# A change to a kernel

A Trainium2 kernel in raw Bass. Each change is traced through the code before it is run; then its result is given, and at the end why.

## The inputs

From the reference program:

~~~python
D_MODEL = 1024
BATCH = 1
SEQ = 256
DEPTH = 2
N_MIXERS = 2
RET_QK_DIM = 256
RET_HEADS = D_MODEL // RET_QK_DIM
RET_V_DIM = 2 * RET_QK_DIM
RET_QK = RET_HEADS * RET_QK_DIM
RET_V = RET_HEADS * RET_V_DIM
RET_CHUNK = 128
ROPE_BASE = 10000.0
DILATED_PAIRS = ((128, 1), (512, 4), (2048, 16))
ATT_GROUPS = 3
ATT_HEAD_DIM = 64
ATT_HEADS = D_MODEL // ATT_HEAD_DIM
ATT_GROUP_W = ATT_HEADS * ATT_HEAD_DIM
BAND_BLOCK = 128
NUM_BUCKETS = 32
MAX_DISTANCE = 2048
D_FF = ((8 * D_MODEL + 3 * 256 - 1) // (3 * 256)) * 256
DEEPNORM_ALPHA = (2 * DEPTH) ** 0.25
DEEPNORM_BETA = (8 * DEPTH) ** -0.25
LN_EPS = 1e-5
GN_EPS = 1e-5
D_MIX = D_MODEL
ATT_HEADS_2 = 8
ATT_HD = 64
D_ATT = ATT_HEADS_2 * ATT_HD
D_CONV = 256
CONV_GROUPS = 4
CONV_K = 31
D_RNN = 256
RNN_BLOCKS = 4
RNN_BD = D_RNN // RNN_BLOCKS
RNN_CONV_K = 4
RG_C = 8.0
Q_BLOCK = 128
EPS = 1e-6
Q0, Q1 = 0, D_ATT
K0, K1 = Q1, Q1 + D_ATT
V0, V1 = K1, K1 + D_ATT
F0, F1 = V1, V1 + ATT_HEADS_2
R0, R1 = C1, C1 + D_RNN
def setup_inputs(seed=0):
    out = dict(first_inputs(seed))
    for name, value in second_inputs(seed + 1).items():
        if name != "x":
            out[name + "_2"] = value
    return out
def setup_inputs(seed=0):
    import zlib
    import numpy as np
    out = dict(_drawn_inputs(seed))
    spreads = {}
    factors = {'rel_bias': 2.99,
     'norm1_g_2': 4.299,
     'conv_dw_b_2': 11.632,
     'conv_ln_g_2': 42.876,
     'conv_ln_b_2': 44.051,
     'rg_conv_b_2': 2.8,
     'rg_b_r_2': 24.07,
     'rg_b_i_2': 8.0,
     'norm2_g_2': 29.693,
     'final_g_2': 35.296}
    for name, (base, spread) in spreads.items():
        noise = np.random.default_rng([zlib.crc32(name.encode()), seed]).standard_normal(out[name].shape)
        drawn = base * np.exp(spread * noise) if base else spread * noise
        out[name] = __import__('jax').numpy.asarray(drawn.astype(out[name].dtype))
    for name, factor in factors.items():
        out[name] = (out[name] * factor).astype(out[name].dtype)
    return out
~~~

## The kernel

This version passes the check below. Parts that the changes do not touch are left out, as marked.

~~~python
from contextlib import ExitStack
import numpy as np
import concourse.bass as bass
from concourse import mybir
F32 = mybir.dt.float32
F32R = mybir.dt.float32r
U32 = mybir.dt.uint32
ACT = mybir.ActivationFunctionType
ALU = mybir.AluOpType
AX = mybir.AxisListType.X
P = 128
T = 256
D = 1024
DB = D // P
TILE = 1024
NC_T = T // P
RH, RQ, RV = 4, 256, 512
# ... lines 18 to 38 left out
U_PICK, U_FREE = 56, 64
U_STEPS = 64
# ... lines 41 to 51 left out
R_ROT, R_COS, R_SIN, R_D = 0, 128, 640, 1152
NRET = 1152 + RH * 384
NATT = G3 * 384 + G3 * AH
V_LNG, V_LNB, V_N1, V_N2, V_FIN = 0, 32, 64, 80, 96
V_CW, V_CB, V_CG, V_CN, V_RW, V_RB, V_BR, V_BI, V_LAM, V_BF, V_EPS1, V_EPS2 = \
    104, 228, 232, 236, 240, 256, 260, 264, 268, 272, 274, 275
NVEC = 276
def build(nc, stream, x_in, consts, ret_c, att_c, vecs, rg_w, keys, scratch, out):
    with ExitStack() as ctx:
        def sb(name, cols, dt=F32):
            return ctx.enter_context(nc.sbuf_tensor(name, [P, *cols], dt))
# ... lines 63 to 69 stand in the diff
        wl = [sb(f"wl{i}", [DB, P], F32R) for i in range(2)]
        mh, ml = sb("mh", [4, T], F32R), sb("ml", [4, T], F32R)
# ... lines 72 to 78 stand in the diff
        unused = picks[:, 2239:2240]
        ps = ctx.enter_context(nc.psum_tensor("ps", [P, 8, 512], F32))
        ps_a, ps_t, ps_x = ps[:, 0:4, :], ps[:, 4:6, :], ps[:, 6:8, :]
        acc = ps_a.rearrange("p a (b t) -> p (a b) t", b=2)
        def ar(off, *shape):
            n = int(np.prod(shape))
            v = arena[:, off:off + n]
            if len(shape) == 2:
                v = v.rearrange("p (a b) -> p a b", a=shape[0])
            elif len(shape) == 3:
# ... lines 89 to 94 left out
        iota, iota16 = cst[:, C_IOTA:C_IOTA + P], cst[:, C_I16:C_I16 + 16]
        zc, squares = ar(0, NC_T, D), ar(2048, D)
        ln_rows = ar(3072, 2, D)
        by_rstd, nst = ar(5120, NC_T, P), ar(5376, NC_T, 8)
# ... lines 99 to 101 left out
        acc_rows = ps_a.rearrange("p (c h) n -> p c h n", c=NC_T)
        xr_halves = xr[:, :, :].rearrange("p c (h n) -> p c h n", h=2)
        zT = [ps[:, bank, at:at + T] for bank, at in
              ((0, 0), (1, 0), (2, 0), (3, 0), (6, 0), (7, 0), (0, T), (1, T))]
        norm_rows = nc.dram_tensor("norm_rows", (104, P), F32, kind="Internal").ap()
        rc = ar(8192, NRET)
        qk, vt, sg = ar(12288, 16, T), ar(16384, NC_T, RH * RV), ar(20480, RVB, T)
# ... lines 109 to 112 left out
        aq, ak, av = ar(8192, 24, T), ar(14336, 24, T), ar(20480, NC_T, G3 * D)
# ... lines 114 to 120 left out
        q2, k2, v2 = ar(8192, 4, T), ar(9216, 4, T), ar(10240, NC_T, 512)
# ... lines 122 to 133 left out
        sc = ar(28672, NC_T * H2, 2, P)
        def pick_part(off, *shape):
            n = int(np.prod(shape))
            names = " ".join("abcd"[:len(shape)])
            return picks[:, off:off + n].rearrange(f"p ({names}) -> p {names}",
                                                   **dict(zip("abcd", shape)))
        cur, best = pick_part(1152, 2, 2, P), pick_part(1664, 2, 2, P)
        cand, cand2 = pick_part(1152, 2, 16, 16), pick_part(1664, 2, 256)
        hot = mh[:, 0:2, :].rearrange("p h (a b) -> p h a b", a=16)
        hot_out, hot = hot, hot.bitcast(F32)
        ee, ge = pick_part(0, 2, NC_T * H2, 16), pick_part(512, NC_T * H2, 16)
        tv, tf, ti = pick_part(768, 2, 2, 16), pick_part(832, 2, 2, 16), pick_part(896, 2, 2, 16).bitcast(U32)
        sv, ci = pick_part(960, 2, 16), pick_part(992, 2, 16).bitcast(U32)
        cr, crf = pick_part(1024, 2, 2, 16).bitcast(U32), pick_part(1088, 2, 2, 16)
# ... lines 148 to 155 stand in the diff
        w_hi, w_lo, mm_done, evac = sem("w_hi"), sem("w_lo"), sem("mm_done"), sem("evac")
        m_hi, m_lo = sem("m_hi"), sem("m_lo")
        const_in, x_in_s, retc_in, attc_in = sem("const_in"), sem("x_in"), sem("retc_in"), sem("attc_in")
        x_turned, x_hi, x_lo = sem("x_turned"), sem("x_hi"), sem("x_lo")
        v_turned, v_copied = sem("values_turned"), sem("values_copied")
        dve_step, act_step = sem("dve_step"), sem("act_step")
        n_acc0, n_mixed, n_row, n_mu, n_zc, n_std, n_by, n_turned, n_hi, n_lo, n_up = (
            sem(f"norm_{s}") for s in "first_chunk mixed_rows residual mean centred std diagonal turned "
            "hi lo updated".split())
        rows_in_vec, rows_copied, rows_stored, ln_in = (
            sem(f"norm_rows_{s}") for s in "turned copied stored loaded".split())
        rope_mm, rope_done = sem("rope_mm"), sem("rope_done")
        r_s, r_sd, r_y, r_yc, r_mean, r_cen, r_sq, r_var, r_std, r_out = (
            sem(f"ret_{s}") for s in "scores decayed y y_copied mean centred squares var std out".split())
        f_mid = sem("ffn_mid")
        b_vec, b_vecc, b_store = sem("bias_vec"), sem("bias_vec_copied"), sem("bias_stored")
        b_in = [sem(f"bias_in{n}") for n in range(4)]
        a_shared = sem("att_scores_bank_shared")
        a_s, a_b, a_m1, a_m, a_e, a_p, a_t, a_tc, a_o, a_oc, a_hi, a_lo = (
            sem(f"att_{s}") for s in "scores biased max1 max exp probs turned turned_copied out out_copied hi lo".split())
        z_done, cum_done = sem("forget_z"), sem("forget_cum")
        z_abs, z_ln = sem("forget_abs"), sem("forget_ln")
        cv_y, cv_mean, cv_cen, cv_sq, cv_var, cv_std, cv_n, cv_o = (
            sem(f"conv_{s}") for s in "y mean centred squares var std normed out".split())
        bd_in, xc_done, rg_mm, rg_sig, rg_la, rg_exp, rg_m2, rg_mult, rg_o = (
            sem(s) for s in "bd_in rnn_x rnn_mm rnn_sigmoid rnn_log_a rnn_exp rnn_m2 rnn_mult rnn_out".split())
        sp_abs, sp_exp = sem("rate_abs"), sem("rate_exp")
        mask_in, rows_in = sem("mask_rounded"), sem("head_rows_in")
        cv_hi, cv_lo, rg_hi, rg_lo = sem("conv_hi"), sem("conv_lo"), sem("rnn_hi"), sem("rnn_lo")
        k_in, p_s, p_sc, pick_step, p_exp, p_e, p_t, p_tc = (
            sem(s) for s in "keys_in peer_scores peer_scores_copied peer_pick_step peer_exp "
# ... lines 187 to 192 stand in the diff
        NORMS = [("ln", "acc", V_LNG, V_LNB), ("ln", "acc", V_LNG + 8, V_LNB + 8),
                 ("ln", "mix", V_LNG + 16, V_LNB + 16), ("ln", "acc", V_LNG + 24, V_LNB + 24),
                 ("rms", None, V_N1, None), ("rms", "mix", V_N2, None),
                 ("rms", "acc", V_N1 + 8, None), ("rms", "mix", V_N2 + 8, None),
                 ("rms", "acc", V_FIN, None)]
        split_before = [8 * sum(j not in (3, 8) for j in range(k)) for k in range(10)]
        ln_before = [sum(m == "ln" for m, *_ in NORMS[:k]) for k in range(10)]
        acc_before = [sum(src == "acc" for _, src, _, _ in NORMS[:k]) for k in range(10)]
        row_before = [2 * sum(src is not None for _, src, _, _ in NORMS[:k]) for k in range(10)]
        mix_before = [8 * sum(src == "mix" for _, src, _, _ in NORMS[:k]) for k in range(10)]
# ... lines 203 to 230 left out
        def _(pool):
            pool.dma_start(cst[:, :], consts).then_inc(const_in, 16)
            pool.dma_start(vec[:, :], vecs).then_inc(const_in, 16)
            pool.dma_start(xr[:, :, :], x_in.rearrange("(c p) d -> p c d", p=P)).then_inc(x_in_s, 16)
            pool.wait_ge(x_turned, 1)
            pool.dma_start(rc, ret_c).then_inc(retc_in, 16)
            def gains(k):
                pool.dma_start(ln_rows, bass.AP(norm_rows.tensor, 8 * k * P, [[0, P], [32 * P, 2], [1, D]])) \
# ... lines 239 to 252 left out
                if h >= 4:
                    pool.wait_ge(a_b, h - 3)
                pool.dma_start(bs[:, h % 4, :, :], bass.AP(
                    scratch.tensor, h * 384, [[1, P], [AH * 384, G3], [1, T]])).then_inc(b_in[h % 4], 16)
            pool.wait_ge(n_up, 4)
            pool.wait_ge(a_b, AH)
            gains(2)
            pool.wait_ge(n_up, 6)
            gains(3)
            for k in range(2):
                pool.wait_ge(n_lo, split_before[5 + 2 * k])
# ... lines 264 to 269 stand in the diff
                pool.wait_ge(o_ready, c + 1)
                pool.dma_start(out[c * P:(c + 1) * P, :], o_rows[:, c, :]).then_inc(o_stored, 16)
            pool.wait_ge(o_stored, 32)
        @block.scalar
        def _(act):
            A = nc.scalar.activation
            steps = [0]
            def link(ins):
                steps[0] = steps[0] + 1
                ins.then_inc(act_step, 1)
                act.wait_ge(act_step, steps[0])
            def hi(b, i=None, body=0):
# ... lines 282 to 287 left out
                A(wh[b % 2][:, :, :], raw[:, b % 4, :].rearrange("p (a b) -> p a b", a=DB), ACT.Copy) \
                    .then_inc(w_hi, 1)
            def evacuate(g, e, dst, func=ACT.Copy, i=None, body=0, ebody=0, scale=1.0, bias=None,
                         src=None, rows=P, back=False):
                n = 0 if i is None else i
                act.wait_ge(mm_done, g + 1 + n * body)
                src = ps_t[0:rows, e % 2, 0:T] if src is None else src
                if back:
                    src = src.rearrange("p (c t) -> p c t", c=NC_T)[:, :, ::-1]
                    dst = dst.rearrange("p (c t) -> p c t", c=NC_T)
                kw = {} if bias is None else {"bias": bias}
                A(dst, src, func, scale=scale, **kw).then_inc(evac, 1)
            def run(g0, e0, count, dst, **kw):
                func = kw.get("func", ACT.Copy)
                with act.Fori(0, count // 4) as i:
                    if func != ACT.Copy:
                        A(unused, ones[:, 0:1], func)
                    for j in range(4):
                        hi(g0 + j + 2, i, 4)
                        evacuate(g0 + j, e0 + j, dst(i * 4 + j), i=i, body=4, **kw)
# ... lines 308 to 314 left out
            def pair_hi(src, u, i=None, step=0, tile=0, body=0):
# ... lines 316 to 319 left out
                A(mh[:, s:s + 2, :], src, ACT.Copy).then_inc(m_hi, 1)
# ... lines 321 to 327 left out
            def norm(k, nxt=None):
                kind, source, gain, bias = NORMS[k]
                eps = V_EPS1 if kind == "ln" else V_EPS2
                A(unused, ones[:, 0:1], ACT.Sqrt)
                for c in range(NC_T):
                    if kind == "ln":
# ... lines 334 to 338 left out
                    centre = {"bias": nst[:, c, 1:2]} if kind == "ln" else {}
                    link(A(squares, xr[:, c, :], ACT.Square, accum_out=nst[:, c, 2:3], **centre))
                    A(nst[:, c, 3:4], nst[:, c, 2:3], ACT.Sqrt, bias=vec[:, eps:eps + 1], scale=1.0 / D) \
# ... lines 342 to 346 left out
                for b in range(DB):
                    act.wait_ge(n_turned, split_before[k] + b + 1)
                    if kind == "ln":
                        A(xh[:, b, :], zT[b], ACT.Identity, bias=vec[:, bias + b:bias + b + 1]).then_inc(n_hi, 1)
                    else:
                        A(xh[:, b, :], zT[b], ACT.Copy, scale=vec[:, gain + b:gain + b + 1]).then_inc(n_hi, 1)
# ... lines 353 to 356 left out
            A(spw[:, 2, :], spw[:, 1, :], ACT.Exp, scale=-1.0).then_inc(sp_exp, 1)
            act.wait_ge(x_turned, 1)
            for g in range(4):
                A(xh[:, 2 * g:2 * g + 2, :], acc[:, 2 * g:2 * g + 2, :], ACT.Copy).then_inc(x_hi, 1)
            act.wait_ge(rows_in_vec, 1)
            A(vec_rows[0:104, :], ps_x[0:104, 0, 0:P], ACT.Copy).then_inc(rows_copied, 1)
# ... lines 363 to 365 left out
            def ret_copy(h):
                act.wait_ge(r_y, h + 1)
                b0 = 4 * (h % 2)
                A(ry[:, 4 * h:4 * h + 4, :], acc[:, b0:b0 + 4, :], ACT.Copy).then_inc(r_yc, 1)
            ret_copy(0)
            ret_copy(1)
            for h in range(RH):
# ... lines 373 to 377 left out
                A(rstat[:, h % 2, 0, :], ps_t[:, 1, 0:T], ACT.Sqrt, bias=vec[:, V_EPS1:V_EPS1 + 1],
                  scale=1.0 / RV).then_inc(r_std, 1)
# ... lines 380 to 392 left out
            def ffn(k):
                name = f"ffn{k}"
                g0, e0, u0 = START[name], EV[name], PAIR[name]
                def a_tiles(g, e, u, i=None):
                    for j in range(4):
                        hi(g + j + 2, i, 12)
                        dst = (fg if j < 2 else fu)[:, u % 2, (j % 2) * T:(j % 2 + 1) * T]
                        evacuate(g + j, e + j, dst, ACT.Silu if j < 2 else ACT.Copy, i=i, body=12)
# ... lines 401 to 417 left out
            run(g0, e0, 8, lambda n: one(aq, n), scale=HD ** -0.5, back=True)
            act.wait_ge(b_vec, 1)
            for g in range(G3):
                A(bv[0:AH, g, :], ps_a[0:AH, g, 0:384], ACT.Copy).then_inc(b_vecc, 1)
            run(g0 + 8, e0 + 8, 16, lambda n: one(aq[:, 8:24, :], n), scale=HD ** -0.5, back=True)
# ... lines 423 to 433 left out
            def turned(h):
                dst = turned_at[h % 2]
                act.wait_ge(a_t, h + 1)
                A(dst[:, 0:512], ps[:, 5, :], ACT.Copy).then_inc(a_tc, 1)
                A(dst[:, 512:1024], ps[:, 6, :], ACT.Copy).then_inc(a_tc, 1)
                A(dst[:, 1024:1152], ps[:, 7, 0:P], ACT.Copy).then_inc(a_tc, 1)
            def outs(p):
                act.wait_ge(a_o, 2 * p + 2)
                A(ao[:, p, :].rearrange("p (c t) -> p c t", c=NC_T),
                  ps[:, 7, T:2 * T].rearrange("p (c t) -> p c t", c=NC_T)[:, :, ::-1], ACT.Copy).then_inc(a_oc, 2)
                act.wait_ge(a_oc, 2 * p + 2)
                A(xh[:, p, :], ao[:, p, :], ACT.Copy).then_inc(a_hi, 1)
# ... lines 446 to 459 left out
            for k in range(2):
                g0, e0 = START[f"b{k}"], EV[f"b{k}"]
                dsts = [(fz[0:H2, 0, :], ACT.Identity, {"bias": vec[0:H2, V_BF + k:V_BF + k + 1], "rows": H2})]
                dsts += [(ca[:, j, :], ACT.Copy, {}) for j in range(2)]
                dsts += [(cg[:, j, :], ACT.Sigmoid, {}) for j in range(2)]
                dsts += [(xrp[:, j, 4:4 + T], ACT.Copy, {}) for j in range(2)]
                dsts += [(gg[:, j, :], ACT.Gelu_apprx_tanh, {}) for j in range(2)]
                dsts += [(q2[:, j, :], ACT.Copy, {"scale": HD ** -0.5}) for j in range(4)]
                dsts += [(k2[:, j, :], ACT.Copy, {}) for j in range(4)]
                dsts += [(vT[:, j % 2, :], ACT.Copy, {}) for j in range(4)]
# ... lines 470 to 480 left out
                def turned2(h):
                    act.wait_ge(a_t, n0 + h + 1)
                    A(p2T, ps_x[:, 0, 0:384], ACT.Copy).then_inc(a_tc, 1)
                def out2(h):
                    r = 64 * (h % 2)
                    act.wait_ge(a_o, n0 + h + 1)
                    A(o2[r:r + HD, h // 2, :], ps_x[r:r + HD, 1, 0:T], ACT.Copy).then_inc(a_oc, 1)
                def heads_hi(j):
                    act.wait_ge(a_oc, n0 + 2 * j + 2)
                    A((mh[:, 1 + j, :] if j < 3 else xh[:, 3, :]), o2[:, j, :], ACT.Copy).then_inc(a_hi, 1)
                for p, m in enumerate(B_ORDER):
                    hi(g0 + p + 2)
                    dst, func, kw = dsts[m]
                    evacuate(g0 + p, e0 + p, dst, func, **kw)
                    j = (p - 9) // 3
                    if p == 1:
                        A(ident_r, ident, ACT.Copy).then_inc(mask_in, 1)
                        A(tri_r, tri, ACT.Copy).then_inc(mask_in, 1)
                        act.wait_ge(z_abs, k + 1)
                        link(A(fz[0:H2, 2, :], fz[0:H2, 1, :], ACT.Exp, scale=-1.0))
                        A(fz[0:H2, 3, :], fz[0:H2, 2, :], ACT.Ln, bias=ones[0:H2, 0:1]).then_inc(z_ln, 1)
                    elif p == 5:
                        act.wait_ge(rg_mm, k + 1)
                        for b in range(2):
                            c = 2 * k + b
                            A(rr[:, b, :], ps_a[:, 0, b * T:(b + 1) * T], ACT.Sigmoid,
                              bias=vec[:, V_BR + c:V_BR + c + 1]).then_inc(rg_sig, 1)
                            A(ri[:, b, :], ps_a[:, 1, b * T:(b + 1) * T], ACT.Sigmoid,
                              bias=vec[:, V_BI + c:V_BI + c + 1]).then_inc(rg_sig, 1)
                    elif p == 8:
                        act.wait_ge(rg_la, k + 1)
                        A(aa, la, ACT.Exp).then_inc(rg_exp, 1)
                        A(th, la, ACT.Tanh, scale=-1.0).then_inc(rg_exp, 1)
# ... lines 514 to 530 left out
                A(xh[:, 6:8, :], o2[:, 6:8, :], ACT.Copy).then_inc(rg_hi, 1)
# ... lines 532 to 534 left out
                A(cstd[:, 0, :], ps_a[:, 3, T:2 * T], ACT.Sqrt, bias=vec[:, V_EPS2:V_EPS2 + 1],
                  scale=1.0 / 256).then_inc(cv_std, 1)
                act.wait_ge(cv_n, k + 1)
                for b in range(2):
                    c = 2 * k + b
                    A(o2[:, 4 + b, :], cy[:, b, :], ACT.Silu, scale=vec[:, V_CG + c:V_CG + c + 1],
                      bias=vec[:, V_CN + c:V_CN + c + 1]).then_inc(cv_o, 1)
                act.wait_ge(cv_o, 2 * k + 2)
                A(xh[:, 4:6, :], o2[:, 4:6, :], ACT.Copy).then_inc(cv_hi, 1)
# ... lines 544 to 546 left out
                def keys_scored(j):
                    for c in range(NC_T):
                        act.wait_ge(p_s, 8 * k + 2 * j + c + 1)
                        A(sc[:, 8 * c + 2 * j:8 * c + 2 * j + 2, :, :],
                          ps_a[:, (2 * j + c) % 4, :].rearrange("p (a b c) -> p a b c", a=2, b=2), ACT.Copy) \
# ... lines 552 to 557 left out
                for q in range(4):
                    hi(gu + q + 2)
                    evacuate(gu + q, eu + q, hid[:, q, :], ACT.Gelu_apprx_tanh)
                    if q == 0:
                        keys_scored(3)
                run(gu + 4, eu + 4, U_PICK - 4, lambda n: one(hid[:, 4:U_PICK, :], n), func=ACT.Gelu_apprx_tanh)
                hi(gu + U_PICK + 2)
                evacuate(gu + U_PICK, eu + U_PICK, hid[:, U_PICK, :], ACT.Gelu_apprx_tanh)
                act.wait_ge(pick_step, 8 * PICK_STEPS * (k + 1))
                A(ge, ge, ACT.Exp).then_inc(p_exp, 1)
                for j in range(U_PICK + 1, U_PICK + 4):
                    hi(gu + j + 2)
# ... lines 570 to 577 stand in the diff
                def gate_rows(n):
# ... lines 579 to 589 stand in the diff
                    src = ps_t[:, (eu + m) % 2, 0:T]
# ... lines 591 to 597 stand in the diff
                    act.wait_ge(g_mm, U_STEPS * k + n + 1)
                    if first < NK:
                        A(hid[:, first:NK, 4 * n:4 * n + 4],
# ... lines 601 to 606 stand in the diff
                    late_hidden(n)
                    if n + 1 < U_STEPS:
                        gate_rows(n + 1)
                    put_gates(n)
                act.wait_ge(g_mul, U_STEPS * (k + 1))
                act.wait_ge(g_late, (U_STEPS - 1) * (k + 1))
                gv, u0 = g0 + 173, PAIR[f"b{k}"]
                pair_hi(hid[:, 0:2, :], u0)
                pair_hi(hid[:, 2:4, :], u0 + 1)
                with act.Fori(0, 31) as i:
# ... lines 617 to 625 left out
        def _(dve):
# ... lines 627 to 633 left out
            def lo(b, i=None, body=0):
# ... lines 635 to 638 left out
                V.tensor_tensor(wl[b % 2][:, :, :], raw[:, b % 4, :].rearrange("p (a b) -> p a b", a=DB),
                                wh[b % 2][:, :, :].bitcast(F32), ALU.subtract).then_inc(w_lo, 1)
# ... lines 641 to 644 left out
            def pair_lo(src, u, i=None, step=0):
# ... lines 646 to 648 left out
                V.tensor_tensor(ml[:, s:s + 2, :], src, mh[:, s:s + 2, :].bitcast(F32), ALU.subtract) \
# ... lines 650 to 655 left out
                                              op0=ALU.mult, op1=ALU.add, **total)
            def mix_tiles(g, k):
                for j in range(8):
                    if j < 7:
                        lo(g + j + 2)
                    if j == 5:
                        dve.wait_ge(n_mixed, mix_before[k] + 4)
                        for c in range(NC_T):
                            link(residual(k, c, slice(0, 1)), wait=(c == 1))
            def norm(k, nxt=None):
# ... lines 666 to 671 stand in the diff
                        else:
                            dve.wait_ge(mm_done, acc_tiles(k))
                        residual(k, c).then_inc(n_row, 1)
                    elif source == "mix":
                        dve.wait_ge(n_mixed, mix_before[k] + 8)
                        residual(k, c, slice(1, 2)).then_inc(n_row, 1)
                    if ln:
                        dve.wait_ge(n_row, row_before[k] + c + 1)
                        if source == "mix":
                            V.tensor_scalar(nst[:, c, 1:2], nst[:, c, 0:1], nst[:, c, 5:6], -1.0 / D,
                                            ALU.add, ALU.mult).then_inc(n_mu, 1)
                        else:
                            V.tensor_scalar(nst[:, c, 1:2], nst[:, c, 0:1], -1.0 / D, None, ALU.mult).then_inc(n_mu, 1)
                def centred(c):
# ... lines 686 to 688 left out
                    V.scalar_tensor_tensor(out=zc[:, c, :], in0=xr[:, c, :], scalar=nst[:, c, 1:2],
# ... lines 690 to 695 left out
                def updated(c):
                    V.scalar_tensor_tensor(out=xr[:, c, :], in0=zc[:, c, :], scalar=nst[:, c, 4:5],
# ... lines 698 to 707 left out
                elif k == 8:
                    dve.wait_ge(ln_in, 16 * 5)
                    V.scalar_tensor_tensor(out=o_rows[:, 0, :], in0=xr[:, 0, :], scalar=nst[:, 0, 4:5],
# ... lines 711 to 718 left out
                elif k == 8:
                    V.scalar_tensor_tensor(out=o_rows[:, 1, :], in0=xr[:, 1, :], scalar=nst[:, 1, 4:5],
# ... lines 721 to 727 left out
                for b in range(DB):
                    dve.wait_ge(n_hi, split_before[k] + b + 1)
                    if ln:
                        V.scalar_tensor_tensor(out=xl[:, b, :], in0=zT[b], scalar=vec[:, bias + b:bias + b + 1],
                                               in1=xh[:, b, :].bitcast(F32), op0=ALU.add, op1=ALU.subtract) \
                            .then_inc(n_lo, 1)
                    else:
                        V.scalar_tensor_tensor(out=xl[:, b, :], in0=zT[b], scalar=vec[:, gain + b:gain + b + 1],
                                               in1=xh[:, b, :].bitcast(F32), op0=ALU.mult, op1=ALU.subtract) \
                            .then_inc(n_lo, 1)
                if ln:
                    if source != "mix":
                        lo(nxt + 1)
                    for c in range(NC_T):
# ... lines 742 to 763 left out
            for g in range(4):
                dve.wait_ge(x_hi, g + 1)
                b = slice(2 * g, 2 * g + 2)
                V.tensor_tensor(xl[:, b, :], acc[:, b, :], xh[:, b, :].bitcast(F32), ALU.subtract).then_inc(x_lo, 1)
            def values(g0, v0, count, dst):
                def copy(n, j, i=None):
                    dve.wait_ge(v_turned, n + 1 + (0 if i is None else i * 4))
                    m = j if i is None else i * 4 + j
                    V.tensor_copy(dst[:, :, bass.ds(m * P, P)],
                                  ps_x[:, n % 2, 0:T].rearrange("p (c n) -> p c n", c=2)).then_inc(v_copied, 1)
# ... lines 774 to 789 left out
            for j in range(16):
# ... lines 791 to 793 left out
                if j % 2 == 0:
                    dve.wait_ge(rope_mm, b + 1)
                    link(V.tensor_tensor(t1, pair, cos, ALU.mult), wait=False)
                    link(V.tensor_tensor(t2, ps_x[:, b % 2, :].rearrange("p (a t) -> p a t", a=2), sin, ALU.mult))
# ... lines 798 to 800 left out
            def ret_decay(h):
# ... lines 802 to 804 left out
                V.tensor_tensor(sd[:, h % 2, :], ps_x[:, h % 2, 0:384], rc[:, R_D + 384 * h:R_D + 384 * (h + 1)],
# ... lines 806 to 874 left out
            def att_max(h):
# ... lines 876 to 881 left out
                for c, first, end in ((1, 0, 768), (0, 768, 1152)):
# ... lines 883 to 885 left out
                    ins = V.tensor_tensor_reduce(out=probs[:, first:end].rearrange("p (g j) -> p g j", g=G3),
                                                 in0=scores[:, first:end].rearrange("p (g j) -> p g j", g=G3),
                                                 in1=bs[:, h % 4, :, T - w:T], scale=1.0, scalar=LOWEST,
# ... lines 889 to 899 left out
            def mixed_rest(src, count, first, end):
                dve.wait_ge(a_hi, count)
                V.tensor_tensor(xl[:, first:end, :], src[:, first:end, :], xh[:, first:end, :].bitcast(F32),
                                ALU.subtract).then_inc(a_lo, 1)
# ... lines 904 to 919 left out
            for k in range(2):
# ... lines 921 to 926 left out
                def short_taps(t):
                    for b in range(2):
                        w = V_RW + (2 * k + b) * RK + t
                        src = xrp[:, b, t + 1:t + 1 + T]
                        if t == 0:
                            c = V_RB + 2 * k + b
                            ins = V.tensor_scalar(xc[:, b, :], src, vec[:, w:w + 1], vec[:, c:c + 1],
                                                  ALU.mult, ALU.add)
                        else:
                            ins = V.scalar_tensor_tensor(out=xc[:, b, :], in0=src, scalar=vec[:, w:w + 1],
# ... lines 937 to 944 left out
                def taps(first, end, blocks=(0, 1)):
                    for t in range(first, end):
                        for b in blocks:
                            w = V_CW + (2 * k + b) * CK + t
                            src = cpad[:, b, t + 2:t + 2 + T]
                            if t == 0:
                                c = V_CB + 2 * k + b
                                ins = V.tensor_scalar(cy[:, b, :], src, vec[:, w:w + 1], vec[:, c:c + 1],
                                                      ALU.mult, ALU.add)
                            else:
                                ins = V.scalar_tensor_tensor(out=cy[:, b, :], in0=src, scalar=vec[:, w:w + 1],
# ... lines 956 to 965 left out
                def value_rows(j):
                    dve.wait_ge(v_turned, v0 + j + 1)
                    V.tensor_copy(v2[:, :, j * P:(j + 1) * P], ps_a[:, 2, 0:T].rearrange("p (c n) -> p c n", c=2)) \
                        .then_inc(v_copied, 1)
                def heads_lo(j):
                    dve.wait_ge(a_hi, DB + 4 * k + j + 1)
                    high, low = (mh[:, 1 + j, :], ml[:, 1 + j, :]) if j < 3 else (xh[:, 3, :], xl[:, 3, :])
                    V.tensor_tensor(low, o2[:, j, :], high.bitcast(F32), ALU.subtract).then_inc(a_lo, 1)
                def mixed_lo(hi_done, lo_done, first):
                    dve.wait_ge(hi_done, k + 1)
                    b = slice(first, first + 2)
                    V.tensor_tensor(xl[:, b, :], o2[:, b, :], xh[:, b, :].bitcast(F32), ALU.subtract).then_inc(lo_done, 1)
# ... lines 978 to 992 left out
                link(V.tensor_tensor(z[0], z[0], z[3], ALU.subtract))
# ... lines 994 to 997 left out
                V.tensor_tensor(decay_r[32:32 + H2, :], z[5], decay_r[0:H2, :].bitcast(F32), ALU.subtract)                     .then_inc(cum_done, 1)
# ... lines 999 to 1072 left out
                V.scalar_tensor_tensor(out=cy, in0=ps_a[:, 3, 0:T].unsqueeze(1).to_broadcast([P, 2, T]),
# ... lines 1074 to 1097 left out
                for i in range(8):
# ... lines 1099 to 1104 left out
                    def rank_hot(s):
                        count(V.tensor_tensor(hot_out, crf[:, s, :, :].unsqueeze(3).to_broadcast(B4),
                                              iota16.unsqueeze(1).unsqueeze(1).to_broadcast(B4), ALU.is_equal))
# ... lines 1108 to 1145 left out
                    count(V.tensor_tensor(ge[:, n:n + 2, :], sv, sv[:, :, 0:1].to_broadcast([P, 2, 16]),
                                          ALU.subtract))
# ... lines 1148 to 1160 left out
                    assert pick[0] == PICK_STEPS
                    lo(g0 + 29 + at[0] + 2)
                    at[0] += 1
                assert at[0] <= 16 + U_PICK
                for j in range(at[0] - 16 + 2, U_PICK + 4):
                    lo(gu + j)
                dve.wait_ge(p_exp, k + 1)
                link(V.tensor_reduce(gd[:, 0, :], ge, AX, ALU.add))
                link(V.reciprocal(gd[:, 1, :], gd[:, 0, :]))
                V.tensor_tensor(ge, ge, gd[:, 1, :].unsqueeze(2).to_broadcast([P, NC_T * H2, 16]), ALU.mult) \
                    .then_inc(p_e, 1)
# ... lines 1172 to 1177 stand in the diff
                    B = [P, 2, 4, P]
                    V.tensor_tensor(oh[n % 2].rearrange("p (a b) n -> p a b n", a=2),
                                    iota.unsqueeze(1).unsqueeze(1).to_broadcast(B),
                                    pickT[:, 0:2, 4 * n:4 * n + 4].unsqueeze(3).to_broadcast(B),
                                    ALU.is_equal).then_inc(g_hot, 1)
                def weigh(n):
                    known = U_FREE + n + 1
                    dve.wait_ge(g_mm, U_STEPS * k + n + 1)
                    dve.wait_ge(evac, e0 + 45 + known)
                    dve.wait_ge(g_put, (U_STEPS - 1) * k + min(n + 1, U_STEPS - 1))
                    h = hid[:, 0:known, 4 * n:4 * n + 4]
                    V.tensor_tensor(h, h, ps_a[:, n % 4, :].rearrange("p (t m) -> p m t", t=4)[:, 0:known, :],
                                    ALU.mult).then_inc(g_mul, 1)
                def late_weigh(n):
# ... lines 1192 to 1198 stand in the diff
                    lo(gu + U_FREE + n + 2)
                    if n:
                        late_weigh(n)
                    weigh(n)
                    if n + 2 < U_STEPS:
                        onehots(n + 2)
                gv, u0 = g0 + 173, PAIR[f"b{k}"]
                pair_lo(hid[:, 0:2, :], u0)
                pair_lo(hid[:, 2:4, :], u0 + 1)
                with dve.Fori(0, 31) as i:
# ... lines 1209 to 1217 left out
        def _(pe):
            M = nc.tensor.matmul
            def passes(out_ap, parts_l, parts_r, first=True, last=True, skip=False):
                (lh, ll), (rh, rl) = parts_l, parts_r
                M(out_ap, lh, rh, start=first, stop=False, skip_group_check=skip)
                M(out_ap, lh, rl, start=False, stop=False, skip_group_check=skip)
                return M(out_ap, ll, rh, start=False, stop=last, skip_group_check=skip)
# ... lines 1225 to 1238 left out
            def tile_b(b, u, j, first=False, last=False, i=None, body=0, ustep=0):
# ... lines 1240 to 1242 left out
                for c in range(NC_T):
                    t = slice(c * P, (c + 1) * P)
                    for h in range(2):
                        ins = passes(ps_a[:, 2 * c + h, :], (mh[:, s, t], ml[:, s, t]),
# ... lines 1247 to 1250 left out
            def last_pair(b, u):
                wait_tile(b, None, 0)
                pe.wait_ge(m_lo, u + 1)
                for j, c, h in ((0, 0, 0), (0, 0, 1), (0, 1, 0), (1, 0, 0), (1, 0, 1), (0, 1, 1), (1, 1, 0), (1, 1, 1)):
# ... lines 1255 to 1258 left out
                    ins = passes(ps_a[:, 2 * c + h, :], (mh[:, s, t], ml[:, s, t]),
# ... lines 1260 to 1265 left out
            def mix_turn(e, j):
                pe.wait_ge(evac, e + j + 1)
                for c in range(NC_T):
                    ins = nc.tensor.transpose(ps_a[:, 2 * c + j // 4, (j % 4) * P:(j % 4 + 1) * P],
# ... lines 1270 to 1275 left out
            def values(g0, e0, v0, count):
                def turn(n, i=None):
# ... lines 1278 to 1281 left out
                    for c in range(NC_T):
                        ins = nc.tensor.transpose(ps_x[:, n % 2, c * P:(c + 1) * P],
# ... lines 1284 to 1296 left out
            def norm(k):
                kind = NORMS[k][0]
                src = zc if kind == "ln" else xr
                for c in range(NC_T):
                    pe.wait_ge(n_by, split_before[k] // 4 + c + 1)
                    if kind == "ln":
                        pe.wait_ge(n_zc, 2 * ln_before[k] + c + 1)
                    for b in range(DB):
                        if c == 1 and b >= 6:
                            pe.wait_ge(n_lo, split_before[k] + b - 5)
                        ins = M(zT[b][:, c * P:(c + 1) * P], src[:, c, b * P:(b + 1) * P], by_rstd[:, c, :],
# ... lines 1308 to 1312 left out
            for c in range(NC_T):
                for b in range(DB):
                    ins = nc.tensor.transpose(acc[:, b, c * P:(c + 1) * P], xr[:, c, b * P:(b + 1) * P], ident)
            ins.then_inc(x_turned, 1)
            nc.tensor.transpose(ps_x[0:104, 0, 0:P], vec[:, 0:104], ident).then_inc(rows_in_vec, 1)
# ... lines 1318 to 1323 left out
            for n in range(16):
                tile_a(RET_G + n, RET_G + n)
                if n % 2 == 0:
# ... lines 1327 to 1329 left out
                    for j in range(2):
                        ins = M(ps_x[:, b % 2, j * T:(j + 1) * T], rc[:, R_ROT:R_ROT + P], qk[:, 2 * b + j, :],
# ... lines 1332 to 1334 left out
            def ret_scores(h):
                if h >= 2:
                    pe.wait_ge(r_sd, h - 1)
                for j in range(2):
                    dst = ps_x[:, h % 2, 0:T] if j == 0 else ps_x[:, h % 2, T:T + P]
                    for b in range(2):
                        ins = M(dst, qk[:, 8 + 2 * h + b, j * P:(j + 1) * P], qk[:, 2 * h + b, j * P:T],
                                start=(b == 0), stop=(b == 1))
                ins.then_inc(r_s, 1)
            def ret_values(h):
# ... lines 1345 to 1347 left out
                for b in range(4):
                    c0 = h * RV + b * P
                    dst = acc[:, 4 * (h % 2) + b, :]
                    M(dst, vt[:, 0, c0:c0 + P], sd[:, h % 2, 0:T], start=True, stop=False)
                    ins = M(dst[:, P:T], vt[:, 1, c0:c0 + P], sd[:, h % 2, T:T + P], start=False, stop=True)
                ins.then_inc(r_y, 1)
            def ret_mean(h):
# ... lines 1355 to 1357 left out
                for b in range(4):
                    ins = M(ps_t[:, 0, 0:T], ones, ry[:, 4 * h + b, :], start=(b == 0), stop=(b == 3))
# ... lines 1360 to 1368 left out
            for h in range(RH):
# ... lines 1370 to 1376 left out
                for b in range(4):
                    ins = M(ps_t[:, 1, 0:T], ones, rsq[:, b, :], start=(b == 0), stop=(b == 3))
# ... lines 1379 to 1415 left out
            for g in range(G3):
                ins = M(ps_a[0:AH, g, 0:384], ac[0:33, G3 * 384 + g * AH:G3 * 384 + (g + 1) * AH],
# ... lines 1418 to 1423 left out
            def att_scores(p):
# ... lines 1425 to 1429 left out
                for n in range(6):
                    for s in range(2):
# ... lines 1432 to 1436 left out
                        ins = M(flat[:, o:o + w], aq[r:r + HD, m, c * P:(c + 1) * P], ak[r:r + HD, m, 0:w],
# ... lines 1438 to 1442 left out
            def att_turn(h):
# ... lines 1444 to 1447 left out
                for g in range(2):
                    dst = ps[:, 5, g * T:(g + 1) * T]
                    nc.tensor.transpose(dst[:, 0:P], probs[:, 768 + g * P:768 + (g + 1) * P], ident)
                    nc.tensor.transpose(dst[:, P:T], probs[:, g * T:g * T + P], ident)
# ... lines 1452 to 1461 left out
            def att_values(p):
                pe.wait_ge(a_tc, 6 * p + 6)
                for g in range(G3):
                    for s in range(2):
                        c0 = g * D + (2 * p + s) * HD
                        M(ps[64 * s:64 * s + HD, 7, T:2 * T], av[:, 0, c0:c0 + HD],
                          turned_at[s][:, g * T:(g + 1) * T], start=(g == 0), stop=False, skip_group_check=True)
                for g in range(G3):
                    for s in range(2):
                        c0, o = g * D + (2 * p + s) * HD, 768 + g * P
                        ins = M(ps[64 * s:64 * s + HD, 7, T + P:2 * T], av[:, 1, c0:c0 + HD],
# ... lines 1473 to 1491 left out
            for k in range(2):
                g0, e0 = START[f"b{k}"], EV[f"b{k}"]
                n0, v0 = AH + H2 * k, 40 + 4 * k
                def rnn_gates():
                    pe.wait_ge(xc_done, k + 1)
                    pe.wait_ge(bd_in, 16 * (k + 1))
                    for m in range(2):
                        for b in range(2):
                            ins = M(ps_a[:, m, b * T:(b + 1) * T], bd[:, m, b, :], xc[:, b, :], start=True, stop=True)
                    ins.then_inc(rg_mm, 1)
                def value_turn(j):
                    pe.wait_ge(evac, e0 + 10 + 3 * j)
                    pe.wait_ge(v_copied, v0 + j)
                    for c in range(NC_T):
                        ins = nc.tensor.transpose(ps_a[:, 2, c * P:(c + 1) * P], vT[:, j % 2, c * P:(c + 1) * P], ident)
                    ins.then_inc(v_turned, 1)
                def att2_scores(h):
# ... lines 1509 to 1518 left out
                    for c in (1, 0):
                        w = T if c else P
                        o = 0 if c else T
                        dst = ps[:, s, o:o + w]
                        M(dst, q2[r:r + HD, hp, c * P:(c + 1) * P], k2[r:r + HD, hp, 0:w], start=True, stop=False)
                        M(dst, decayed, decay_r[:, 0:w], start=False, stop=False)
                        ins = M(dst[:, w - P:w], ident_r, tri_r, start=False, stop=True)
                    ins.then_inc(a_s, 1)
                def att2_turn(h):
# ... lines 1528 to 1531 left out
                    nc.tensor.transpose(ps_x[:, 0, 0:P], p2[:, s, T:T + P], ident)
                    nc.tensor.transpose(ps_x[:, 0, P:T], p2[:, s, 0:P], ident)
                    nc.tensor.transpose(ps_x[:, 0, T:T + P], p2[:, s, P:T], ident).then_inc(a_t, 1)
                def att2_out(h):
# ... lines 1536 to 1540 left out
                    dst = ps_x[r:r + HD, 1, 0:T]
                    M(dst, v2[:, 0, h * HD:(h + 1) * HD], p2T[:, 0:T], start=True, stop=False)
                    M(dst[:, P:T], v2[:, 1, h * HD:(h + 1) * HD], p2T[:, T:T + P], start=False, stop=True) \
# ... lines 1544 to 1561 left out
                def conv_sum(src, ready, at, done):
                    pe.wait_ge(ready, k + 1)
                    for b in range(2):
                        ins = M(ps_a[:, 3, at:at + T], ones, src[:, b, :], start=(b == 0), stop=(b == 1))
# ... lines 1566 to 1595 left out
                def key_scores(j):
                    pe.wait_ge(evac, e0 + 29 + 4 * j + 4)
                    pe.wait_ge(k_in, 16 * (k + 1))
                    for c in range(NC_T):
                        if j >= 2:
                            pe.wait_ge(p_sc, 8 * k + 2 * j + c - 3)
                        for h in (2 * j, 2 * j + 1):
                            for s in range(2):
                                o = (h % 2) * 256 + s * P
                                ins = M(ps_a[:, (2 * j + c) % 4, o:o + P], pq[:, 2 * h + s, c * P:(c + 1) * P],
# ... lines 1606 to 1615 left out
                run(tile_a, g0 + 49, e0 + 49, U_PICK - 4)
                for j in range(U_PICK, U_PICK + 4):
                    tile_a(g0 + 45 + j, e0 + 45 + j)
                pe.wait_ge(p_e, k + 1)
                for c in range(NC_T):
                    for m, src in enumerate((ee[:, 0, :, :], ee[:, 1, :, :], ge)):
                        ins = nc.tensor.transpose(ps_x[:, c, m * P:(m + 1) * P],
                                                  src[:, 8 * c:8 * c + 8, :].rearrange("p h j -> p (h j)"), ident)
                ins.then_inc(p_t, 1)
                for j in range(U_PICK + 4, U_FREE):
# ... lines 1626 to 1640 stand in the diff
                pe.wait_ge(g_mul, U_STEPS * (k + 1))
                gv, u0 = g0 + 173, PAIR[f"b{k}"]
                for j in range(4):
                    tile_b(gv + j, u0 + j // 2, j % 2, first=(j == 0))
                with pe.Fori(0, 30) as i:
                    for j in range(4):
                        tile_b(gv + 4 + j, u0 + 2 + j // 2, j % 2, i=i, body=4, ustep=2)
                tile_b(gv + 124, u0 + 62, 0)
                tile_b(gv + 125, u0 + 62, 1)
                last_pair(gv + 126, u0 + 63)
# ... lines 1651 to 1691 left out
def kernel(**inputs):
# ... lines 1693 to 1718 left out
    for k in range(2):
        w = a["w_in_2"][k]
        forget = np.zeros((D, P), np.float32)
# ... lines 1722 to 1754 left out
    arrays = {"stream": stream, "x": a["x"].reshape(T, D), "consts": constants(), "ret_c": retention_constants(),
# ... lines 1756 to 1758 left out
    args = {k: nc.dram_tensor(k + "_dram", v.shape, F32, kind="ExternalInput").ap() for k, v in arrays.items()}
    scratch = nc.dram_tensor("bias_scratch", (G3, AH, 384), F32, kind="Internal").ap()
    out = nc.dram_tensor("out_dram", (T, D), F32, kind="ExternalOutput").ap()
# ... lines 1762 to 1764 left out
    return r.results[0]["out_dram"].reshape(1, T, D)
~~~

## The check

Each version is built for the chip and then run in the instruction-level simulator with its race detector on. The run must end, and the outputs must be finite and agree with the reference within bounds. A version can fail by a data race, a semaphore race, a deadlock, NaN or inf, wrong values, a read of memory that it has not written, or a refusal by the build. The simulator fills memory that was never written with NaN and refuses most reads of bytes that still belong to an earlier tile. The race detector takes semaphore waits and drains, with what follows from them, as order. Queue order serves between TensorE's matmuls and transposes, except in the row-tile case below; on another engine it does not order a compute instruction's write after an earlier compute instruction's read, whatever the distance. It also counts as data races, when nothing orders them, two engines on one PSUM bank and 32-partition quadrant, reads included; two matmuls from different row tiles of one tiling mode into one bank and quadrant; and two Pool instructions in which different Q7 cores both read or both write the same 16 partitions, the cores being counted from each operand's start partition. A wait on an engine's compute instruction covers its earlier compute instructions. Most reads of SBUF or PSUM bytes last written under another tensor's name are refused, padding included.

## Change 1, to the kernel above

~~~diff
--- before.py
+++ after.py
@@ -63,7 +63,10 @@
         def sem(name):
             return ctx.enter_context(nc.semaphore(name))
         arena = sb("arena", [32768])
-        xr = sb("xr", [NC_T, D])
+        with nc.sbuf_tensor("xr", [P, NC_T, D], F32) as xr:
+            pass
+        gated_lo = sb("gated_lo", [3, 3, P], F32R)
+        raw_hid = sb("raw_hid", [2, 448])
         xh, xl = sb("xh", [DB, T], F32R), sb("xl", [DB, T], F32R)
         raw = sb("raw", [4, TILE])
         wh = [sb(f"wh{i}", [DB, P], F32R) for i in range(2)]
@@ -72,7 +75,10 @@
         cst = sb("cst", [NCONST])
         vec = sb("vec", [NVEC])
         pickT = sb("pickT", [3, T])
-        picks = sb("picks", [2240])
+        with nc.sbuf_tensor("picks", [P, 2240], F32) as picks:
+            pass
+        gated_hi, gated = sb("gated_hi", [3, 3, P], F32R), sb("gated", [3, P])
+        gT_hi, gT_lo = sb("gT_hi", [T], F32R), sb("gT_lo", [448])[:, 0:T]
         rate = sb("rate", [4])
         head_rows = sb("head_rows", [H2], F32R)
         ident_r, tri_r, decay_r = mh[:, 0, 0:P], mh[:, 0, P:T], ml[:, 0, :]
@@ -148,8 +154,7 @@
         gd = pick_part(2176, 2, NC_T * H2)
         e1T, e2T, gT = (pickT[:, m, :] for m in range(3))
         oh = [t.rearrange("p a (b n) -> p (a b) n", b=2) for t in (mh, ml)]
-        gated = [pick_part(512 * n, 4, P) for n in range(3)]
-        raw_hid = [pick_part(1536 + T * n, T) for n in range(2)]
+        x_store = nc.dram_tensor("residual_rows", (T, D), F32, kind="Internal").ap()
         hid = ar(0, NK, T)
         o_rows = ar(8192, NC_T, D)
         raw_ready = [sem(f"raw_ready{i}") for i in range(4)]
@@ -187,6 +192,8 @@
             "peer_picked peer_turned peer_turned_copied".split())
         g_hot, g_gated = sem("peer_onehots"), sem("peer_gated_rows")
         g_mm, g_mul = sem("peer_gates"), sem("peer_weighted")
+        g_split, g_gated_lo = sem("peer_gate_low_parts"), sem("peer_gated_low_rows")
+        x_stored, x_back = sem("residual_stored"), sem("residual_loaded")
         g_put, g_late = sem("peer_gates_put"), sem("peer_late_weighted")
         o_ready, o_stored = sem("out_ready"), sem("out_stored")
         block = ctx.enter_context(nc.Block())
@@ -264,6 +271,20 @@
                 pool.dma_start(bd, rg_w[k]).then_inc(bd_in, 16)
                 pool.wait_ge(n_lo, split_before[6 + 2 * k])
                 pool.dma_start(pk, keys[k]).then_inc(k_in, 16)
+                pool.dma_start(x_store.rearrange("(c p) d -> p c d", p=P), xr[:, :, :]).then_inc(x_stored, 16)
+                pool.wait_ge(x_stored, 16 * (k + 1))
+                pool.wait_ge(g_split, k + 1)
+                for n in range(U_STEPS):
+                    if n >= 3:
+                        pool.wait_ge(g_mm, U_STEPS * k + n - 2)
+                    for j in range(2):
+                        t = 4 * n + j
+                        ins = nc.gpsimd.tensor_scalar(gated_lo[:, n % 3, j, :], iota, e1T[:, t:t + 1],
+                                                      gT_lo[:, t:t + 1], ALU.is_equal, ALU.mult)
+                    ins.then_inc(g_gated_lo, 1)
+                pool.wait_ge(g_mul, U_STEPS * (k + 1))
+                pool.wait_ge(g_late, (U_STEPS - 1) * (k + 1))
+                pool.dma_start(xr[:, :, :], x_store.rearrange("(c p) d -> p c d", p=P)).then_inc(x_back, 16)
             pool.wait_ge(m_lo, PAIR["b1"] + 10)
             pool.dma_start(ln_rows[:, 0, :], bass.AP(norm_rows.tensor, V_FIN * P, [[0, P], [1, D]])).then_inc(ln_in, 16)
             for c in range(NC_T):
@@ -570,8 +591,8 @@
                     evacuate(gu + j, eu + j, hid[:, j, :], ACT.Gelu_apprx_tanh)
                 act.wait_ge(p_t, k + 1)
                 for c in range(NC_T):
-                    A(pickT[:, 0:3, c * P:(c + 1) * P], ps_x[:, c, 0:384].rearrange("p (a b) -> p a b", a=3),
-                      ACT.Copy).then_inc(p_tc, 1)
+                    A(pickT[:, 0:3, c * P:(c + 1) * P], ps_x[:, c, 0:384].rearrange("p (a b) -> p a b", a=3), ACT.Copy)
+                    A(gT_hi[:, c * P:(c + 1) * P], ps_x[:, c, 256:384], ACT.Copy).then_inc(p_tc, 1)
                 for j in range(U_PICK + 4, U_FREE):
                     hi(gu + j + 2)
                     evacuate(gu + j, eu + j, hid[:, j, :], ACT.Gelu_apprx_tanh)
@@ -579,11 +600,12 @@
                     act.wait_ge(g_hot, U_STEPS * k + n + 1)
                     if n >= 3:
                         act.wait_ge(g_mm, U_STEPS * k + n - 2)
-                    for j in range(4):
+                    for j in range(3):
                         t = 4 * n + j
-                        ins = A(gated[n % 3][:, j, :], oh[n % 2][:, j, :].bitcast(F32), ACT.Copy,
-                                scale=gT[:, t:t + 1])
-                    ins.then_inc(g_gated, 1)
+                        A(gated_hi[:, n % 3, j, :], oh[n % 2][:, j, :].bitcast(F32), ACT.Copy, scale=gT[:, t:t + 1])
+                    A(gated_lo[:, n % 3, 2, :], oh[n % 2][:, 2, :].bitcast(F32), ACT.Copy, scale=gT_lo[:, t:t + 1])
+                    A(gated[:, n % 3, :], oh[n % 2][:, 3, :].bitcast(F32), ACT.Copy, scale=gT[:, t + 1:t + 2]) \
+                        .then_inc(g_gated, 1)
                 def late_hidden(n):
                     g, m, known = gu + U_FREE + n, U_FREE + n, 4 * n
                     act.wait_ge(mm_done, g + 1)
@@ -591,7 +613,7 @@
                     if n:
                         if n >= 3:
                             act.wait_ge(g_late, (U_STEPS - 1) * k + n - 2)
-                        A(raw_hid[n % 2][:, 0:known], src[:, 0:known], ACT.Gelu_apprx_tanh)
+                        A(raw_hid[:, n % 2, 0:known], src[:, 0:known], ACT.Gelu_apprx_tanh)
                     A(hid[:, m, known:T], src[:, known:T], ACT.Gelu_apprx_tanh).then_inc(evac, 1)
                 def put_gates(n):
                     first = U_FREE + n + 1
@@ -601,6 +623,8 @@
                           ps_a[:, n % 4, :].rearrange("p (t m) -> p m t", t=4)[:, first:NK, :], ACT.Copy) \
                             .then_inc(g_put, 1)
                 act.wait_ge(p_tc, 2 * (k + 1))
+                act.wait_ge(x_stored, 16 * (k + 1))
+                act.wait_ge(g_split, k + 1)
                 gate_rows(0)
                 for n in range(U_STEPS):
                     hi(gu + U_FREE + n + 2)
@@ -666,6 +690,8 @@
                 kind, source, gain, bias = NORMS[k]
                 ln, split = kind == "ln", k not in (3, 8)
                 def chunk_row(c):
+                    if k in (6, 8):
+                        dve.wait_ge(x_back, 16 * (k // 2 - 2))
                     if source == "acc":
                         if c == 0:
                             dve.wait_ge(n_acc0, acc_before[k] + 1)
@@ -1172,6 +1198,7 @@
                 for j in range(U_PICK + 4, U_FREE + 2):
                     lo(gu + j)
                 dve.wait_ge(p_tc, 2 * (k + 1))
+                V.tensor_tensor(gT_lo, gT, gT_hi[:, :].bitcast(F32), ALU.subtract).then_inc(g_split, 1)
                 def onehots(n):
                     if n >= 2:
                         dve.wait_ge(g_mm, U_STEPS * k + n - 1)
@@ -1192,7 +1219,7 @@
                     dve.wait_ge(evac, e0 + 45 + U_FREE + n + 1)
                     dve.wait_ge(g_put, (U_STEPS - 1) * k + n)
                     h = hid[:, U_FREE + n, 0:4 * n]
-                    V.tensor_tensor(h, h, raw_hid[n % 2][:, 0:4 * n], ALU.mult).then_inc(g_late, 1)
+                    V.tensor_tensor(h, h, raw_hid[:, n % 2, 0:4 * n], ALU.mult).then_inc(g_late, 1)
                 onehots(0)
                 onehots(1)
                 for n in range(U_STEPS):
@@ -1626,15 +1653,18 @@
                     tile_a(g0 + 45 + j, e0 + 45 + j)
                 def gates(n):
                     pe.wait_ge(g_gated, U_STEPS * k + n + 1)
+                    pe.wait_ge(g_gated_lo, U_STEPS * k + n + 1)
                     if n >= 4:
                         pe.wait_ge(g_mul, U_STEPS * k + n - 3)
                         pe.wait_ge(g_put, (U_STEPS - 1) * k + n - 3)
                     elif n == 0:
                         pe.wait_ge(p_sc, 8 * (k + 1))
-                    for j in range(4):
-                        ins = M(ps_a[:, n % 4, j * P:(j + 1) * P], gated[n % 3][:, j, :],
-                                oh[n % 2][:, 4 + j, :].bitcast(F32), start=True, stop=True)
-                    ins.then_inc(g_mm, 1)
+                    for j in range(3):
+                        dst = ps_a[:, n % 4, j * P:(j + 1) * P]
+                        M(dst, gated_hi[:, n % 3, j, :], oh[n % 2][:, 4 + j, :], start=True, stop=False)
+                        M(dst, gated_lo[:, n % 3, j, :], oh[n % 2][:, 4 + j, :], start=False, stop=True)
+                    M(ps_a[:, n % 4, 3 * P:4 * P], gated[:, n % 3, :], oh[n % 2][:, 7, :].bitcast(F32),
+                      start=True, stop=True).then_inc(g_mm, 1)
                 for n in range(U_STEPS):
                     tile_a(g0 + 45 + U_FREE + n, e0 + 45 + U_FREE + n)
                     gates(n)
~~~

### Trace

1. The hunks in order.
   - `xr` is opened and closed at once; `gated_lo` [3,3,128] and `raw_hid` [2,448] follow it.
   - `picks` is treated likewise, followed by `gated_hi`, `gated`, `gT_hi` and `gT_lo`.
   - The old `gated` and `raw_hid` views go; a DRAM tensor `residual_rows` comes.
   - New semaphores are `g_split`, `g_gated_lo`, `x_stored` and `x_back`.
   - Pool stores `xr`, builds `gated_lo` rows j=0,1 for 64 steps, then reloads `xr`.
   - ACT also copies gate values to `gT_hi`, and writes `gated_hi` j=0..2, `gated_lo` j=2 and `gated` for j=3. `raw_hid` indexing changes. ACT waits on `x_stored` and `g_split`.
   - DVE waits on `x_back` in norms 6 and 8 and computes `gT_lo`.
   - PE uses two F32R matmuls for j=0..2 and one fp32 matmul for j=3, in banks 0..3.

2. Space. `xr` holds 2\*1024 = 2048 columns, 8192 bytes. `gated_lo` has 1152 and `raw_hid` 896, in all 2048. `picks` has 2240 columns; 1152 + 384 + 256 + 448 = 2240. Each size is a multiple of 32 bytes (4608, 3584, 1536, 1024, 1792), so if released space is handed out again in order, the overlays fit exactly and later tensors keep their addresses. SBUF use does not grow.

3. Does the store of `xr` catch its final value? Pool waits `n_lo >= split_before[6 + 2 * k]`, which is every split of norm 5 (k=0) or norm 7 (k=1). The last `n_lo` follows the last `zT` block, hence PE's reads of `xr`, and these follow `n_by`, the squares and both residual halves. For an rms norm nothing centred is written back in the printed lines. The store therefore reads settled bytes last written as `xr`.

4. Who may write over `xr` next? Pool waits `x_stored >= 16*(k+1)` before its first `gated_lo`. ACT waits for the same value before `gate_rows(0)`, and `raw_hid` is first written in `late_hidden(1)`, later still. The Trainium skill's DMA page says only the full 16 means that all data has moved; full multiples are used.

5. Reload. Pool waits `g_mul >= 64*(k+1)` and `g_late >= 63*(k+1)`. The last `weigh` waited on `g_mm` of step 63, so PE has read every `gated_lo` slot, which itself required Pool's and ACT's writes. `g_late` counts n=1..63, that is 63, and covers the reads of `raw_hid`. The DMA rewrites all 2048 columns under the name `xr`. Norm 6 waits 16\*(3-2)=16 and norm 8 waits 16\*(4-2)=32 before any residual; ACT and PE reach `xr` through `n_row` and `n_by`. `mix_tiles` for norm 7 comes after norm 6. No early `xr` access remains in the printed lines.

6. DRAM. The load follows Pool's own wait on `x_stored`. Does the k=1 store overwrite rows that the k=0 load still reads? It is behind norm 7's `n_lo`, which lies behind norm 6's wait on `x_back` 16. Ordered; the same chain keeps each semaphore to one transfer in flight.

7. The overlay on `picks`. `gT_hi` (1536..1791) is written after `p_t`, which follows `p_e`, DVE's last picking instruction. `gated_hi` covers `ee` and `ge` at 0..767; both chunks' transposes end before `p_t`, since the increment is on the last. `gT_lo` occupies 1792..2047, with padding to 2239. ACT's `unused` column 2239 falls in that padding and no printed line reads it under either name.

8. In k=1, could the picking read bytes last written as `gated_hi`? The old views already covered 0..2047, the same range now written, so a value kept from k=0 would already have been destroyed. The k=0 trip must also write before reading, or fail by a read of memory that it has not written. Most of the picking lines are left out; the printed ones show no carried value.

9. Low part. DVE waits `p_tc >= 2*(k+1)`; the increment now sits on the `gT_hi` copy, and waiting on it covers the earlier `pickT` copy. `gT_lo = gT - gT_hi`, then `g_split`. Pool and ACT both wait on it. ACT's `scale=gT` of its own output is covered by its wait on `p_tc`. Pool's `iota` and `e1T` reads follow `g_split`, which lies behind `const_in` users and ACT's copies.

10. Slots by hand, k=0.
    - n=0,1,2 use slots 0,1,2 unguarded after the store.
    - n=3 returns to slot 0 and waits `g_mm >= 1`, step 0 finished, on both ACT and Pool.
    - n=30 waits 28, step 27 finished, slot 0.
    - n=63 waits 61, step 60, slot 0.
    - In k=1, n=3 waits 65, step 0 of the second trip.

    Slots of the earlier trip are free through `g_mul` and the norms.

11. Are the rows right? `oh[0..3]` are e1 one-hots of tokens 4n..4n+3 and `oh[4..7]` are e2. Pool forms `(iota == e1T[t]) * gT_lo[t]` for t=4n,4n+1. After ACT's loop t=4n+2, so `gated_lo` row 2 takes t and `gated` takes t+1=4n+3 with `oh[3]`. All four tokens match.

12. Precision. `gated_hi` is the F32R rounding of gate times 1, the same rounding as `gT_hi`. The one-hot is exact in F32R, so hi plus lo restores the gate closely. `oh` and the gated tiles are written under F32R; the j=3 pair is fp32 against a bitcast fp32.

13. PSUM. Bank n%4: j=0 starts and adds its low part, then j=1 starts. The Trainium skill's PSUM page says a start clears bits over the bank and not the data; each earlier group is finished, so nothing is lost. At n=4 the waits `g_mul >= 1` and `g_put >= 1` free bank 0. The final fp32 matmul carries `g_mm`, and matmuls complete in program order by the TensorE page.

14. Operand rules. Pool touches only SBUF, fp32 in, F32R out, with two fp32 [P,1] scalars; every operand starts at partition 0, so each core keeps its own 16 partitions. Whether the builder objects to F32R output on Pool, the Trainium skill does not say; no printed line refuses it.

15. Can it stall? ACT waits `x_stored`, which needs only norm 5. Pool waits `g_split`, which needs ACT's copies issued before ACT's waits. PE step n needs Pool step n, which needs PE step n-3. DVE's one-hots for n need step n-2. Pool's next work, k=1's `bd` load, awaited norm 6 already, and norm 6 needs `x_back`, issued before it. There is no cycle.

16. Weighing. No fault is found. The riskiest access is writing `gated_lo` and `raw_hid` over the live residual; it is closed by the `x_stored` waits before and by `dve.wait_ge(x_back, 16 * (k // 2 - 2))` after a full reload. Residual doubt rests on the address reuse and on Pool's F32R output. The forecast is that the version passes.

Verdict before the run: it passes the check (chance of passing: 82 in 100).

### Result

The version passed the check.

## Why change 1 passed

A near version read memory that it had not written, or went out of bounds:

~~~text
RuntimeError: Attempt to read data for sbuf tensor xr (id: 7) accessed memory that's potentially conflicting with
  - xh (line 62, 
~~~

From that version to this one:

~~~diff
--- before.py
+++ after.py
@@ -67,5 +67,5 @@
             pass
         gated_lo = sb("gated_lo", [3, 3, P], F32R)
-        raw_hid = sb("raw_hid", [2, T])
+        raw_hid = sb("raw_hid", [2, 448])
         xh, xl = sb("xh", [DB, T], F32R), sb("xl", [DB, T], F32R)
         raw = sb("raw", [4, TILE])
~~~

The easiest place to break is the overlay. `xr` is opened and closed at once, so its 2048 fp32 columns (8192 bytes per partition) are free for the next tensors while the kernel goes on using `xr`. `gated_lo` takes 3\*3\*128 = 1152 columns and `raw_hid` with `[2, 448]` takes 896. Together they make 2048, so `xh` starts just past `xr`.

The columns read in `raw_hid` stop at 4\*63 = 252 of 448, so the rest is padding for placement. With `[2, T]` the two tensors took 1152 + 512 = 1664 columns, and `xh` would begin 384 columns (1536 bytes) inside `xr`. The near version's message names exactly that pair: a read of `xr` meeting `xh`. The deciding rule, that most reads of bytes last written under another name are refused, comes from the check and the message; the addresses are inferred from the sizes.

The two tensors that remain over `xr` are kept apart in time. `pool.wait_ge(x_stored, 16 * (k + 1))` and ACT's like wait precede their first writes. The reload follows `g_mul` and `g_late`, rewrites all of `xr`, and `dve.wait_ge(x_back, 16 * (k // 2 - 2))` holds back norms 6 and 8. The `picks` overlay also sums exactly: 1152 + 384 + 256 + 448 = 2240.

The trace in hindsight. Step 2 decided it: it added both overlays up exactly and saw that later tensors keep their addresses. Steps 4 and 5 closed the order in time.

Step 15 is false in "needs only norm 5". That fits k=0; at k=1 the wait is for 32, and the second store waits for `split_before[8]`, which includes norm 7. The absence of a cycle still stands, since norm 7 comes before that store.

Step 2 rested on "if released space is handed out again in order", a guess about the allocator; the pass and the near message agree with it. Step 8 rested in part on left-out picking lines; the pass shows no refused read there. Step 14's open doubt, F32R output from a Pool `tensor_scalar`, is settled for the build and simulator only; on the chip it is not run.

To carry over. When a tensor is released early and its bytes are reused while it is still live, add up the replacements' columns against it, since a shortfall puts the next long-lived tensor inside it. Then check the save and reload waits around every replacement's first write and last read.
